# Final norm and prompt output tail: sum of squares split in two parts, output groups shared among VectorE, ScalarE and GpSimd

A Trainium2 kernel in raw Bass, reviewed for correctness before it was run.

## The reference

~~~python
import math
import jax, jax.numpy as jnp
from jax import lax
import numpy as np
D_MODEL = 2048
BATCH = 1
SEQ = 256
DEPTH = 1
DEC_BATCH = 8
DEC_SEQ = 1
PAST_LEN = 2048
PAGE_SIZE = 128
D_MIX = D_MODEL
W_LRU = D_MIX // 2
W_SSD = D_MIX - W_LRU
LRU_HEADS = 16
LRU_BLOCK = W_LRU // LRU_HEADS
LRU_C = 8.0
SSD_HEAD_DIM = 64
SSD_HEADS = W_SSD // SSD_HEAD_DIM
SSD_GROUPS = 2
SSD_HPG = SSD_HEADS // SSD_GROUPS
SSD_STATE = 128
SSD_CHUNK = 128
CONV_W = 4
SSD_CONV_DIM = W_SSD + 2 * SSD_GROUPS * SSD_STATE
IN_COLS = 2 * W_LRU + W_SSD + SSD_CONV_DIM + SSD_HEADS
D_FF = 5632
N_MOD = 9
EPS = 1e-6
kernel_name = "hymba_style_rglru_ssd_macaron_decoder_step"
def rmsnorm(x, g):
    xf = x.astype(jnp.float32)
    y = xf * lax.rsqrt(jnp.mean(xf * xf, axis=-1, keepdims=True) + EPS)
    return (y * g.astype(jnp.float32)).astype(x.dtype)
def modulate(h, shift, scale):
    return h * (1.0 + scale[:, None, :]) + shift[:, None, :]
def swiglu(h, w_up, w_down):
    g, u = jnp.split(h @ w_up, 2, axis=-1)
    return (jax.nn.silu(g) * u) @ w_down
def causal_conv(x, buf, w, b):
    T = x.shape[1]
    xp = jnp.concatenate([buf.astype(x.dtype), x], axis=1)
    y = b
    for k in range(CONV_W):
        y = y + w[k] * xp[:, k:k + T]
    return y, xp[:, xp.shape[1] - (CONV_W - 1):]
def rg_lru(x, h0, w_a, b_a, w_i, b_i, lam):
    Bsz, T, _ = x.shape
    xf = x.astype(jnp.float32)
    xb = xf.reshape(Bsz, T, LRU_HEADS, LRU_BLOCK)
    r = jax.nn.sigmoid(jnp.einsum('bthi,hij->bthj', xb, w_a).reshape(Bsz, T, W_LRU) + b_a)
    i = jax.nn.sigmoid(jnp.einsum('bthi,hij->bthj', xb, w_i).reshape(Bsz, T, W_LRU) + b_i)
    log_a = -LRU_C * r * jax.nn.softplus(-lam.astype(jnp.float32))
    a = jnp.exp(log_a)
    bt = jnp.sqrt(-jnp.expm1(2.0 * log_a)) * (i * xf)
    def combine(e1, e2):
        a1, b1 = e1
        a2, b2 = e2
        return a1 * a2, a2 * b1 + b2
    a_cum, b_cum = lax.associative_scan(combine, (a, bt), axis=1)
    h = a_cum * h0.astype(jnp.float32)[:, None, :] + b_cum
    return h, h[:, -1]
def ssd_scan(x, dt, A, Bm, Cm, h0):
    b, T = x.shape[0], x.shape[1]
    Lc = min(SSD_CHUNK, T)
    pad = (-T) % Lc
    if pad:
        padw = lambda t: jnp.pad(t, [(0, 0), (0, pad)] + [(0, 0)] * (t.ndim - 2))
        x, dt, Bm, Cm = padw(x), padw(dt), padw(Bm), padw(Cm)
    nc = (T + pad) // Lc
    G, E, P, N = SSD_GROUPS, SSD_HPG, SSD_HEAD_DIM, SSD_STATE
    x = x.reshape(b, nc, Lc, G, E, P)
    dt = dt.reshape(b, nc, Lc, G, E)
    Bm = Bm.reshape(b, nc, Lc, G, N)
    Cm = Cm.reshape(b, nc, Lc, G, N)
    dA_cs = jnp.cumsum(dt * A.reshape(G, E), axis=2)
    xdt = x * dt[..., None]
    diff = dA_cs[:, :, :, None] - dA_cs[:, :, None, :]
    causal = jnp.tril(jnp.ones((Lc, Lc), dtype=bool))[:, :, None, None]
    Lmat = jnp.exp(jnp.where(causal, diff, -jnp.inf))
    CB = jnp.einsum('bclgn,bcsgn->bclsg', Cm, Bm)
    M = CB[..., None] * Lmat
    y_diag = jnp.einsum('bclsge,bcsgep->bclgep', M, xdt)
    decay_last = jnp.exp(dA_cs[:, :, -1:] - dA_cs)
    states = jnp.einsum('bclgn,bclge,bclgep->bcgepn', Bm, decay_last, xdt)
    chunk_decay = jnp.exp(dA_cs[:, :, -1])
    def step(h, inp):
        s, d = inp
        return d[..., None, None] * h + s, h
    h_init = h0.astype(jnp.float32).reshape(b, G, E, P, N)
    hT, h_in = lax.scan(step, h_init, (jnp.moveaxis(states, 1, 0), jnp.moveaxis(chunk_decay, 1, 0)))
    h_in = jnp.moveaxis(h_in, 0, 1)
    y_off = jnp.einsum('bclgn,bcgepn,bclge->bclgep', Cm, h_in, jnp.exp(dA_cs))
    y = (y_diag + y_off).reshape(b, nc * Lc, SSD_HEADS, P)[:, :T]
    return y, hT.reshape(b, SSD_HEADS, P, N)
def hybrid_mixer(h, lru_h0, lru_buf0, ssm_h0, ssd_buf0, p):
    Bsz, T, _ = h.shape
    proj = h @ p['w_in']
    o1 = W_LRU
    o2 = o1 + W_LRU
    o3 = o2 + W_SSD
    o4 = o3 + SSD_CONV_DIM
    xl, gl, z, xbc, dt_raw = jnp.split(proj, [o1, o2, o3, o4], axis=-1)
    xl, lru_buf = causal_conv(xl, lru_buf0, p['lru_conv_w'], p['lru_conv_b'])
    hl, lru_hT = rg_lru(xl, lru_h0, p['lru_wa'], p['lru_ba'], p['lru_wi'], p['lru_bi'], p['lru_lambda'])
    out_l = hl * jax.nn.gelu(gl.astype(jnp.float32))
    xbc, ssd_buf = causal_conv(xbc, ssd_buf0, p['ssd_conv_w'], p['ssd_conv_b'])
    xbc = jax.nn.silu(xbc.astype(jnp.float32))
    xs, Bm, Cm = jnp.split(xbc, [W_SSD, W_SSD + SSD_GROUPS * SSD_STATE], axis=-1)
    dt = jax.nn.softplus(dt_raw.astype(jnp.float32) + p['ssd_dt_bias'].astype(jnp.float32))
    A = -jnp.exp(p['ssd_A_log'].astype(jnp.float32))
    xs4 = xs.reshape(Bsz, T, SSD_HEADS, SSD_HEAD_DIM)
    y, ssm_hT = ssd_scan(xs4, dt, A,
                         Bm.reshape(Bsz, T, SSD_GROUPS, SSD_STATE),
                         Cm.reshape(Bsz, T, SSD_GROUPS, SSD_STATE), ssm_h0)
    y = y + p['ssd_D'].astype(jnp.float32)[:, None] * xs4
    y = y.reshape(Bsz, T, W_SSD) * jax.nn.silu(z.astype(jnp.float32))
    y = rmsnorm(y, p['ssd_norm_g'])
    out = jnp.concatenate([out_l, y], axis=-1).astype(h.dtype) @ p['w_out']
    return out, (lru_hT, lru_buf, ssm_hT, ssd_buf)
def decoder_layer(x, c, lru_h0, lru_buf0, ssm_h0, ssd_buf0, p):
    mod = jax.nn.silu(c) @ p['w_ada'] + p['b_ada']
    sh1, sc1, g1, sh2, sc2, g2, sh3, sc3, g3 = jnp.split(mod, N_MOD, axis=-1)
    h = modulate(rmsnorm(x, p['g_ffn1']), sh1, sc1)
    x = x + 0.5 * g1[:, None, :] * swiglu(h, p['w_up1'], p['w_down1'])
    h = modulate(rmsnorm(x, p['g_mix']), sh2, sc2)
    o, new_state = hybrid_mixer(h, lru_h0, lru_buf0, ssm_h0, ssd_buf0, p)
    x = x + g2[:, None, :] * o
    h = modulate(rmsnorm(x, p['g_ffn2']), sh3, sc3)
    x = x + 0.5 * g3[:, None, :] * swiglu(h, p['w_up2'], p['w_down2'])
    return x, new_state
def setup_inputs(seed: int = 0) -> dict:
    key = jax.random.key(seed)
    ks = iter(jax.random.split(key, 48))
    f32 = jnp.float32
    nrm = lambda shape, s: jax.random.normal(next(ks), shape, f32) * s
    L = DEPTH
    u = jax.random.uniform(next(ks), (L, W_LRU), f32, 0.9, 0.999)
    a_base = u ** (1.0 / LRU_C)
    lru_lambda = jnp.log(a_base) - jnp.log1p(-a_base)
    dt0 = jnp.exp(jax.random.uniform(next(ks), (L, SSD_HEADS), f32, math.log(1e-3), math.log(1e-1)))
    ssd_dt_bias = dt0 + jnp.log(-jnp.expm1(-dt0))
    ssd_A_log = jnp.log(jax.random.uniform(next(ks), (L, SSD_HEADS), f32, 1.0, 16.0))
    return {
        'x_prompt': nrm((BATCH, SEQ, D_MODEL), 1.0),
        'x_sample': nrm((DEC_BATCH, DEC_SEQ, D_MODEL), 1.0),
        'c_prompt': nrm((BATCH, D_MODEL), 1.0),
        'c_sample': nrm((DEC_BATCH, D_MODEL), 1.0),
        'state_lru_h': nrm((L, DEC_BATCH, W_LRU), 0.5),
        'state_lru_conv': nrm((L, DEC_BATCH, CONV_W - 1, W_LRU), 1.0),
        'state_ssm': nrm((L, DEC_BATCH, SSD_HEADS, SSD_HEAD_DIM, SSD_STATE), 0.1),
        'state_ssd_conv': nrm((L, DEC_BATCH, CONV_W - 1, SSD_CONV_DIM), 1.0),
        'w_ada': nrm((L, D_MODEL, N_MOD * D_MODEL), 0.5 * D_MODEL ** -0.5),
        'b_ada': nrm((L, N_MOD * D_MODEL), 0.01),
        'g_ffn1': 1.0 + nrm((L, D_MODEL), 0.02),
        'w_up1': nrm((L, D_MODEL, 2 * D_FF), D_MODEL ** -0.5),
        'w_down1': nrm((L, D_FF, D_MODEL), D_FF ** -0.5),
        'g_mix': 1.0 + nrm((L, D_MODEL), 0.02),
        'w_in': nrm((L, D_MODEL, IN_COLS), D_MODEL ** -0.5),
        'lru_conv_w': nrm((L, CONV_W, W_LRU), CONV_W ** -0.5),
        'lru_conv_b': nrm((L, W_LRU), 0.01),
        'lru_wa': nrm((L, LRU_HEADS, LRU_BLOCK, LRU_BLOCK), LRU_BLOCK ** -0.5),
        'lru_ba': nrm((L, W_LRU), 0.01),
        'lru_wi': nrm((L, LRU_HEADS, LRU_BLOCK, LRU_BLOCK), LRU_BLOCK ** -0.5),
        'lru_bi': nrm((L, W_LRU), 0.01),
        'lru_lambda': lru_lambda,
        'ssd_conv_w': nrm((L, CONV_W, SSD_CONV_DIM), CONV_W ** -0.5),
        'ssd_conv_b': nrm((L, SSD_CONV_DIM), 0.01),
        'ssd_dt_bias': ssd_dt_bias,
        'ssd_A_log': ssd_A_log,
        'ssd_D': 1.0 + nrm((L, SSD_HEADS), 0.1),
        'ssd_norm_g': 1.0 + nrm((L, W_SSD), 0.02),
        'w_out': nrm((L, D_MIX, D_MODEL), D_MIX ** -0.5),
        'g_ffn2': 1.0 + nrm((L, D_MODEL), 0.02),
        'w_up2': nrm((L, D_MODEL, 2 * D_FF), D_MODEL ** -0.5),
        'w_down2': nrm((L, D_FF, D_MODEL), D_FF ** -0.5),
        'w_ada_f': nrm((D_MODEL, 2 * D_MODEL), 0.5 * D_MODEL ** -0.5),
        'b_ada_f': nrm((2 * D_MODEL,), 0.01),
        'g_final': 1.0 + nrm((D_MODEL,), 0.02),
    }
def reference(x_prompt, x_sample, c_prompt, c_sample, state_lru_h, state_lru_conv, state_ssm,
              state_ssd_conv, w_ada, b_ada, g_ffn1, w_up1, w_down1, g_mix, w_in, lru_conv_w,
              lru_conv_b, lru_wa, lru_ba, lru_wi, lru_bi, lru_lambda, ssd_conv_w, ssd_conv_b,
              ssd_dt_bias, ssd_A_log, ssd_D, ssd_norm_g, w_out, g_ffn2, w_up2, w_down2,
              w_ada_f, b_ada_f, g_final):
    xp, xs = x_prompt, x_sample
    bp = x_prompt.shape[0]
    dtp = x_prompt.dtype
    new_p = ([], [], [], [])
    new_s = ([], [], [], [])
    for l in range(DEPTH):
        p = {
            'w_ada': w_ada[l], 'b_ada': b_ada[l], 'g_ffn1': g_ffn1[l], 'w_up1': w_up1[l],
            'w_down1': w_down1[l], 'g_mix': g_mix[l], 'w_in': w_in[l],
            'lru_conv_w': lru_conv_w[l], 'lru_conv_b': lru_conv_b[l], 'lru_wa': lru_wa[l],
            'lru_ba': lru_ba[l], 'lru_wi': lru_wi[l], 'lru_bi': lru_bi[l],
            'lru_lambda': lru_lambda[l], 'ssd_conv_w': ssd_conv_w[l], 'ssd_conv_b': ssd_conv_b[l],
            'ssd_dt_bias': ssd_dt_bias[l], 'ssd_A_log': ssd_A_log[l], 'ssd_D': ssd_D[l],
            'ssd_norm_g': ssd_norm_g[l], 'w_out': w_out[l], 'g_ffn2': g_ffn2[l],
            'w_up2': w_up2[l], 'w_down2': w_down2[l],
        }
        xp, sp = decoder_layer(
            xp, c_prompt,
            jnp.zeros((bp, W_LRU), dtp),
            jnp.zeros((bp, CONV_W - 1, W_LRU), dtp),
            jnp.zeros((bp, SSD_HEADS, SSD_HEAD_DIM, SSD_STATE), dtp),
            jnp.zeros((bp, CONV_W - 1, SSD_CONV_DIM), dtp), p)
        xs, ss = decoder_layer(xs, c_sample, state_lru_h[l], state_lru_conv[l], state_ssm[l],
                               state_ssd_conv[l], p)
        for j in range(4):
            new_p[j].append(sp[j])
            new_s[j].append(ss[j])
    def final(x, c):
        shf, scf = jnp.split(jax.nn.silu(c) @ w_ada_f + b_ada_f, 2, axis=-1)
        return modulate(rmsnorm(x, g_final), shf, scf)
    y_prompt = final(xp, c_prompt).astype(x_prompt.dtype)
    y_sample = final(xs, c_sample).astype(x_sample.dtype)
    lru_h_prompt = jnp.stack(new_p[0]).astype(state_lru_h.dtype)
    lru_conv_prompt = jnp.stack(new_p[1]).astype(state_lru_conv.dtype)
    ssm_prompt = jnp.stack(new_p[2]).astype(state_ssm.dtype)
    ssd_conv_prompt = jnp.stack(new_p[3]).astype(state_ssd_conv.dtype)
    lru_h_sample = jnp.stack(new_s[0]).astype(state_lru_h.dtype)
    lru_conv_sample = jnp.stack(new_s[1]).astype(state_lru_conv.dtype)
    ssm_sample = jnp.stack(new_s[2]).astype(state_ssm.dtype)
    ssd_conv_sample = jnp.stack(new_s[3]).astype(state_ssd_conv.dtype)
    return (y_prompt, y_sample, lru_h_prompt, lru_conv_prompt, ssm_prompt, ssd_conv_prompt,
            lru_h_sample, lru_conv_sample, ssm_sample, ssd_conv_sample)
_drawn_inputs = setup_inputs
def setup_inputs(seed=0):
    import zlib
    import numpy as np
    out = dict(_drawn_inputs(seed))
    spreads = {}
    factors = {'g_ffn1': 8.0,
     'lru_ba': 34.135,
     'lru_bi': 8.0,
     'ssd_conv_b': 3.297,
     'ssd_D': 30.303,
     'ssd_norm_g': 64.0,
     'g_ffn2': 22.539,
     'b_ada_f': 4.318,
     'g_final': 8.594}
    for name, (base, spread) in spreads.items():
        noise = np.random.default_rng([zlib.crc32(name.encode()), seed]).standard_normal(out[name].shape)
        drawn = base * np.exp(spread * noise) if base else spread * noise
        out[name] = __import__('jax').numpy.asarray(drawn.astype(out[name].dtype))
    for name, factor in factors.items():
        out[name] = (out[name] * factor).astype(out[name].dtype)
    return out
~~~

## The kernel before

This version passed the check below.

Parts that the change does not touch are left out, as marked.

~~~python
from contextlib import ExitStack
import concourse.bass as bass
from concourse import mybir
F32 = mybir.dt.float32
F32R = mybir.dt.float32r
ALU = mybir.AluOpType
ACT = mybir.ActivationFunctionType
AX_X = mybir.AxisListType.X
P = 128
D = 2048
KD = D // P
NT = 256
NB = 8
COLS = NT + NB
FF = 5632
KF = FF // P
NCHUNK = 2
KC = KF // NCHUNK
UPS = KC // 2
QS = KD // 4
UNITS = QS * UPS
DNS = KD // 2
W = 1024
KW = W // P
NHEAD = 16
NSTATE = 128
CW = 4
CONV_C = W + 2 * 2 * NSTATE
KX = CONV_C // P
IN_COLS = 2 * W + W + CONV_C + NHEAD
EPS = 1e-6
PAIR = 256
PIECE = 4 * PAIR
CPAD = CW - 1 + NT + NB * CW
COUT = CPAD - (CW - 1)
# ... lines 36 to 38 left out
S_XBC = S_FF1 + NCHUNK * (UPS + DNS)
S_DT = S_XBC + 1
S_LRU = S_XBC + KX // 4 + 1
S_Z = S_LRU + KW // 2
S_OUT = S_Z + KW // 4
S_FF2 = S_OUT + KD // 4
S_END = S_FF2 + NCHUNK * (UPS + DNS)
Z_SLOTS = (2, 4, 5, 7)
NORM_STEPS = (S_FF1, S_XBC, S_FF2)
PIECES = {
# ... lines 49 to 52 left out
WIDE = {"full": PAIR, "down": PAIR, "dt": P}
# ... lines 54 to 75 left out
ROW_AT, ROW_COPIES, ROW_TILES, ROWS = packed(blocks_of_rows())
C_TILES = -(-(9 * KD) // P)
E_TILES = 4
OUT_BLOCKS = [
# ... lines 80 to 83 left out
C_ROWS = 16 * len([c for c in ROW_COPIES if c[2] < C_TILES])
EARLY_ROWS = 16 * len([c for c in ROW_COPIES if C_TILES <= c[2] < E_TILES])
LATE_ROWS = 16 * (len([c for c in ROW_COPIES if c[2] >= E_TILES]) + 3)
OUT_AT, OUT_COPIES, OUT_TILES, OUT_ROWS = packed(OUT_BLOCKS)
# ... lines 88 to 99 left out
def build(nc, ins, outs):
    with ExitStack() as ctx:
        def sb(name, shape, dt=F32):
            return ctx.enter_context(nc.sbuf_tensor(name, shape, dt))
        def sem(name):
            return ctx.enter_context(nc.semaphore(name))
# ... lines 106 to 183 left out
        main = ctx.enter_context(nc.psum_tensor("main", [P, 4, 512], F32))
        b4, b5, b6, b7 = (ctx.enter_context(nc.psum_tensor(f"b{n}", [P, 512], F32))
# ... lines 186 to 210 left out
        prep_turned, prep_done = sem("prep_turned"), sem("prep_done")
        st_made, st_placed = sem("st_made"), sem("st_placed")
        bc_made, d_ready, e_ready, cexp_raw, m_ready = (sem(n) for n in (
            "bc_made", "d_ready", "e_ready", "cexp_raw", "m_ready"))
        y_made, y_placed = sem("y_made"), sem("y_placed")
        gate_made, gate_taken, decay_tanh, decay_ready, sqrt_ready, hl_ready, out_l_ready, ix_ready = (
            sem(n) for n in ("gate_made", "gate_taken", "decay_tanh", "decay_ready", "sqrt_ready",
                             "hl_ready", "out_l_ready", "ix_ready"))
        col_spread, spread_done = sem("col_spread"), sem("spread_done")
        st_in = [sem(f"st_in{i}") for i in range(4)]
        st_out = [sem(f"st_out{i}") for i in range(4)]
        st_new, st_prod, st_sum = sem("st_new"), sem("st_prod"), sem("st_sum")
        z_tanh, sz_ready = sem("z_tanh"), sem("sz_ready")
        out_turned, out_rows_ready, stored = sem("out_turned"), sem("out_rows_ready"), sem("stored")
        y_turned, y_ready, ys_made, ys_ready = sem("y_turned"), sem("y_ready"), sem("ys_made"), sem("ys_ready")
        scaled, shift_made, shift_copied = sem("scaled"), sem("shift_made"), sem("shift_copied")
        h_captured, xdt_ready = sem("h_captured"), sem("xdt_ready")
        w_up = [ins[n][0].rearrange("(k p) n -> p k n", p=P) for n in ("w_up1", "w_up2")]
        w_down = [ins[n][0].rearrange("(k p) n -> p k n", p=P) for n in ("w_down1", "w_down2")]
        w_in = ins["w_in"][0].rearrange("(k p) n -> p k n", p=P)
        w_out = ins["w_out"][0].rearrange("(k p) n -> p k n", p=P)
        w_ada = ins["w_ada"][0].rearrange("(k p) n -> p k n", p=P)
        w_ada_f = ins["w_ada_f"].rearrange("(k p) n -> p k n", p=P)
        ssm_in = ins["state_ssm"][0].rearrange("b (t q) p n -> t (q p) b n", q=2)
        ssm_out = outs["ssm_sample"][0].rearrange("b (t q) p n -> t (q p) b n", q=2)
        def rows_of(name):
            a = ins[name]
            flat = {1: "a -> (a)", 2: "a b -> (a b)", 3: "a b c -> (a b c)",
                    4: "a b c d -> (a b c d)"}[len(a.shape)]
            return (a if len(a.shape) == 1 else a.rearrange(flat)).rearrange("(r p) -> r p", p=P)
        def smallcol(name, n, at=0):
# ... lines 242 to 266 left out
        LAST_E, LAST_O = e, o
        GAP_STEPS = (S_XBC, S_FF2)
# ... lines 269 to 297 left out
        group_at.update({38: range(37, 39), 40: range(39, 40)})
        assert [n for u in sorted(group_at) for n in group_at[u]] == list(range(40))
        slot_landed, stream_landed = [32] * 4, []
        for n in range(40):
            slot_landed[n % 4] += 16 if stream(n)[0] is None else 32
            stream_landed.append(slot_landed[n % 4])
        E_DT = [g[4] for g in plan if g[0] == "dt"][0]
        XBC_AT = [(g[1], g[4], g[5]) for g in plan if g[0] == "xbc"]
        Z_AT = [(g[1], g[4], g[5]) for g in plan if g[0] == "z"]
        XL_AT = [(g[1], g[4]) for g in plan if g[0] == "lru"]
        DRAIN_GL = [g[5] for g in plan if g[0] == "lru"][0]
        N1 = QS * 5
        N2 = N1 + KD + 1
        S_LAST = S_END - DNS
        GROUPS = [(g, c) for g in range(4) for c in range(2)]
        PIECE_KIND = {"up": "full", "down": "down", "dt": "dt", "xbc": "full", "lru": "full",
                      "z": "full", "out": "full"}
        def turns(seg):
            for i in range(seg[2]):
                yield i, i == seg[2] - 1
        def at_step(seg, i, k):
            kind, s0_, _, per, e0, o0, _ = seg
            s = i * per + (s0_ + k)
            if kind == "down":
                return s, i * (per // 2) + (e0 + (k + 1) // 2), i * (per // 2) + (o0 + k // 2), k % 2
            return s, i * per + (e0 + k), i * per + (o0 + k), 0
        def last_kind(n):
            return PIECE_KIND[plan[n + 1][0]] if n + 1 < len(plan) else None
        def differs(n):
            return last_kind(n) != PIECE_KIND[plan[n][0]]
        def unit_source(seg, i, k, j):
# ... lines 329 to 377 left out
        def row_copies(eng, copies, landed):
            for name, r, tile, at, m in copies:
                dst = rowbuf[at:at + m, tile, :] if tile < E_TILES else latebuf[at:at + m, tile - E_TILES, :]
                eng.dma_start(dst, rows_of(name)[r:r + m, :]).then_inc(landed, 16)
        def y_bank(n):
            return b4[:, :] if n % 5 == 2 else main[:, (0, 1, None, 2, 3)[n % 5], :]
        def item_place(n):
            q, i = n // 4, n % 4
            return 4 * (q // 2) + i, slice(4 * (q % 2), 4 * (q % 2) + 4)
        FIRST_PIECES = {3: (1, 2, 3)}
        LATE_COPIES = [c for c in ROW_COPIES if c[2] >= E_TILES]
# ... lines 389 to 394 left out
        def _(sp):
            def ada_load(a):
                vec, k = divmod(a, KD)
                sp.wait_ge(ada_used, a - 3)
                if vec >= SHF:
                    src = w_ada_f[:, k, (vec - SHF) * D:(vec - SHF + 1) * D]
                else:
                    src = w_ada[:, k, vec * D:(vec + 1) * D]
                sp.dma_start(ada[:, k % 4, :], src).then_inc(ada_landed[k % 4], 16)
            row_copies(sp, [c for c in ROW_COPIES if c[2] < C_TILES], c_rows)
            for i in range(8):
                for v in range(2):
                    sp.dma_start(quarter_slot(i)[:, v], quarter_columns(0, i, v)).then_inc(
                        (ada_landed, first_landed)[i // 4][i % 4], 16)
            for u in range(UNITS):
                if u == 2:
                    sp.wait_ge(rows_turned, 2 + KD // 2)
                n = u - 4
                if 0 <= n < 40:
                    sp.wait_ge(ada_used, n + (5 if n >= 4 else 1))
                    q, i = stream(n)
                    if q is None:
                        sp.dma_start(ada[:, n % 4, :], w_ada[:, i, G1 * D:(G1 + 1) * D]).then_inc(ada_landed[n % 4], 16)
                    else:
                        for v in range(2):
                            sp.dma_start(quarter_slot(n % 4)[:, v], quarter_columns(q, i, v)).then_inc(ada_landed[n % 4], 16)
                if u >= 4:
                    sp.wait_ge(lo_done, 2 * u - 6)
                for g, src in enumerate(quarter_unit(u)):
                    dst = raw[:, u % 4, g * PIECE:(g + 1) * PIECE].rearrange("p (k n) -> p k n", k=4)
                    sp.dma_start(dst, src).then_inc((w_landed, u_landed)[g][u % 4], 16)
                if u % 4 == 2:
                    for a in loads_at.get(u // 4, ()):
                        ada_load(a)
            for n, seg in enumerate(plan):
                kind, s_first, _, per, _, _, what = seg
                for i, _ in turns(seg):
                    for k in range(per):
                        s = at_step(seg, i, k)[0]
                        for j in range(4):
                            sp.wait_ge(lo_done, s * 8 + (2 * j - 6))
                            wide = WIDE[PIECE_KIND[kind]]
                            nk = sum(PIECES[PIECE_KIND[kind]][2 * j:2 * j + 2])
                            dst = raw[:, j, 0:nk * wide].rearrange("p (k n) -> p k n", n=wide)
                            sp.dma_start(dst, unit_source(seg, i, k, j)).then_inc(w_landed[j], 16)
                            for a in loads_at.get(s, ()):
                                if j != (2 if s >= S_XBC and s < S_FF2 else (0, 1, 1, 2)[a % 4]):
                                    continue
                                if a == G3 * KD:
                                    sp.wait_ge(h_ready, 3 * KD)
                                    sp.wait_ge(stored, 16 * (len(OUT_COPIES) + 1))
                                ada_load(a)
            for q in range(4):
                sp.wait_ge(y_ready, 2 * q + 2)
                sp.dma_start(outs["y_prompt"][0].rearrange("(c p) n -> p c n", p=P)[:, :, q * 512:(q + 1) * 512],
                             yrows[:, :, q * 512:(q + 1) * 512]).then_inc(stored, 16)
            sp.wait_ge(ys_ready, 1)
            sp.dma_start(outs["y_sample"].rearrange("b s (t p) -> (b s t) p", p=P),
                         ysrow[:, :]).then_inc(stored, 16)
            for i in range(4):
                sp.wait_ge(st_out[i], 16 * 4)
            sp.wait_ge(stored, 16 * (len(OUT_COPIES) + 1 + 5))
        @block.gpsimd
        def _(pool):
            ch = Chain(pool, pool_chain)
            ch.link(pool.memset(ident[:, :], 0.0))
            ch.link(pool.affine_select(out=ident[:, :], in_=ident[:, :], compare_op=ALU.not_equal,
                                       fill=1.0, base=0, pattern=[[-1, P]], channel_multiplier=1))
            ch.link(pool.memset(ones[:, :], 1.0))
# ... lines 464 to 520 left out
                pool.tensor_copy(outcol[:, OUT_AT["lru_h_prompt"] + 2 * q:OUT_AT["lru_h_prompt"] + 2 * q + 2],
                                 rec[:, :, NT - 1])
                dst = outcol[:, OUT_AT["lru_h_sample"]:OUT_AT["lru_h_sample"] + NB * KW].rearrange(
                    "p (b t) -> p t b", t=KW)
                pool.tensor_copy(dst[:, 2 * q:2 * q + 2, :], rec[:, :, NT:COLS]).then_inc(h_captured, 1)
            pool.wait_ge(samp_placed, 2)
            for n in range(16):
                sample_item(n)
                if n % 4 == 1:
                    capture(6 + n // 4)
                    if n // 4 < 2:
                        history(8 + n // 4)
                    if n // 4:
                        capture_h(n // 4 - 1)
            capture_h(3)
        @block.scalar
        def _(act):
            ch = Chain(act, act_chain)
            A = nc.scalar.activation
            def hi_piece(s, m, kind):
                v = s * 8 + m
                act.wait_ge((u_landed if s < UPS and m % 2 else w_landed)[m // 2], s * 16 + 16)
                if v >= 4:
                    act.wait_ge(piece_used, v - 3)
                A(split_view(w_hi, m, kind), raw_piece(m, kind), ACT.Copy).then_inc(hi_done, 1)
            def pieces_ahead(s, j, kind, nxt):
                for m in (2 * j + 3, 2 * j + 4):
                    if m == 3 and s in NORM_STEPS or s == S_OUT and m < 8:
                        continue
                    if m < 8:
                        hi_piece(s, m, kind)
                    elif nxt is not None:
                        hi_piece(s + 1, m - 8, nxt)
            def ada_copy(vec):
                act.wait_ge(ada_used, vec * KD + KD)
                A((gap_sum if vec == SC3 else ada_sum)[:, :], (b7 if vec == G1 else b4)[:, :], ACT.Copy).then_inc(ada_copied, 1)
            def quarter_copy(q):
                act.wait_ge(ada_used, 8 + UPS * q if q == 0 else 8 + UPS * (q - 1) + 8)
                A(ada_sum[:, 0:PAIR], b4[:, 0:PAIR], ACT.Copy).then_inc(ada_copied, 1)
            def quarter_hi(q, inserts):
                ks = slice(4 * q, 4 * q + 4)
                act.wait_ge(aff_ready, 5 * q + 1)
                A(h_hi[:, ks, NT:COLS], samp[:, ks, :], ACT.Copy).then_inc(hhi_ready, 1)
                for kk in range(4):
                    act.wait_ge(aff_ready, 5 * q + 2 + kk)
# ... lines 566 to 569 left out
            def norm_std(n, width):
                act.wait_ge(sumsq_spread, n)
                A(rstd[:, :], b6[:, 0:COLS], ACT.Sqrt, bias=eps[:, 0:1], scale=1.0 / width).then_inc(std_ready, 1)
            def norm_hi(shift, a0, s, inserts):
                for k in range(KD):
# ... lines 575 to 577 left out
                    if k == 0:
                        act.wait_ge(aff_ready, a0 + 2)
                        A(h_hi[:, :, NT:COLS], samp[:, :, :], ACT.Copy).then_inc(hhi_ready, 1)
                    if k in inserts:
                        hi_piece(s, inserts[k], "full")
# ... lines 583 to 588 left out
            for b in range(KD // 2):
                act.wait_ge(xs_placed, 1)
                act.wait_ge(rows_placed, 3 + b)
                if b >= 2:
                    act.wait_ge(square_added, b - 1)
                A((part, part2)[b % 2][:, :, :], x[:, 2 * b:2 * b + 2, :], ACT.Square).then_inc(square_made, 1)
            norm_std(1, D)
            quarter_copy(0)
            hi_piece(0, 0, "full")
            quarter_hi(0, FIRST_PIECES)
            def conv_first(idx):
                step, par, before = pair_of_conv(idx)
                r = idx % 2
                act.wait_ge(piece_used, 8 * step + (8 if par else 4))
                if idx < 2:
                    act.wait_ge(mix_init, 1)
# ... lines 605 to 607 left out
                A(cin[:, r, :, CW - 1:SAMP0], main[:, 2 * par:2 * par + 2, 0:NT], ACT.Copy)
                A(windows(r)[:, :, :, CW - 1], main[:, 2 * par:2 * par + 2, NT:COLS], ACT.Copy).then_inc(drained[par], 1)
                act.wait_ge(drained[par], before + 1)
                act.wait_ge(hist_ready, idx + 1)
                if idx:
                    act.wait_ge(conv_ready, 2 * idx)
                for j in range(2):
                    w, b = conv_params(idx, j)
                    A(cfull[:, j, :], cin[:, r, j, 0:COUT], ACT.Identity, bias=b,
                      scale=w(0)).then_inc(conv0_ready, 1)
            def xbc_silu(idx):
                act.wait_ge(conv_ready, 2 * (idx + 1))
# ... lines 620 to 656 left out
            def act_tasks(kind, t, j):
# ... lines 658 to 707 left out
                if kind == "lru":
# ... lines 709 to 712 left out
                    if j == 3:
# ... lines 714 to 719 left out
                        for h in range(2):
                            by = lam2[:, 0, 2 * t + h:2 * t + h + 1]
                            act.wait_ge(decay_ready, 2 * t + h + 1)
                            A(th[:, 0, h, :], th[:, 0, h, :], ACT.Tanh, bias=by, scale=by).then_inc(decay_tanh, 1)
                        act.wait_ge(decay_tanh, 2 * (t + 1))
                        A(th[:, 0, :, :], th[:, 0, :, :], ACT.Sqrt, scale=0.25).then_inc(sqrt_ready, 1)
                if (kind == "lru" and j == 0 and t) or (kind == "z" and u == 0):
                    q = t - 1 if kind == "lru" else 3
# ... lines 728 to 733 left out
                if kind == "z" and u in Z_SLOTS:
                    p_ = Z_SLOTS.index(u)
                    par = p_ % 2
                    act.wait_ge(piece_used, 8 * Z_AT[p_ // 2][0] + (8 if par else 4))
                    act.wait_ge(out_l_ready, 4)
                    if p_:
                        act.wait_ge(sz_ready, p_)
                    A(silu_g[:, :, :], main[:, 2 * par:2 * par + 2, 0:COLS], ACT.Tanh, scale=0.5).then_inc(z_tanh, 1)
                if kind == "z" and u == 7:
                    for m in (3, 4, 5):
                        hi_piece(S_OUT, m, "full")
                    norm_std(3, W)
                    for k in range(KW):
                        act.wait_ge(aff_ready, N2 + k + 1)
                        A(h_hi[:, KW + k, :], xbc[:, k, :], ACT.Copy).then_inc(hhi_ready, 1)
                        if k in (3, 6):
                            hi_piece(S_OUT, 6 if k == 3 else 7, "full")
                if kind == "out":
                    if u == 2:
                        act.wait_ge(out_turned, 2)
                        A(outrow[:, 0:4, :], b5[:, :].rearrange("p (a n) -> p a n", n=P), ACT.Copy)
                        A(outrow[:, 4, :], b6[:, 0:P], ACT.Copy).then_inc(out_rows_ready, 1)
                        act.wait_ge(out_rows_ready, 1)
                        for name, r, tile, at, m in OUT_COPIES:
# ... lines 758 to 767 left out
            for u in range(UNITS):
# ... lines 769 to 776 left out
                if q == 0:
                    act.wait_ge(piece_used, 2 * u + 1)
                    A(acc_g[:, two, :], main[:, 0:2, 0:COLS], ACT.Copy).then_inc(drained[0], 1)
                    act.wait_ge(piece_used, 2 * u + 2)
                    A(acc_u[:, two, :], main[:, 2:4, 0:COLS], ACT.Copy).then_inc(drained[1], 1)
                if pair == 9 and q < QS - 1:
                    quarter_hi(q + 1, {})
# ... lines 784 to 793 left out
            for n, seg in enumerate(plan):
                kind, s_first, count, per, _, _, what = seg
                nxt = last_kind(n)
                for i, last in turns(seg):
                    for k in range(per):
                        s, e_, o_, par = at_step(seg, i, k)
                        follows = nxt if last and k == per - 1 else PIECE_KIND[kind]
                        for j in range(4):
                            if s == S_OUT - 1 and j == 3:
                                for t in range(KW):
                                    if t % 4 == 0:
                                        act.wait_ge(piece_used, 8 * S_OUT - 3 + t // 4)
                                    A(h_hi[:, t, :], out_l[:, t, :], ACT.Copy).then_inc(hhi_ready, 1)
                            pieces_ahead(s, j, PIECE_KIND[kind], follows)
                            if kind == "up" and j == 1:
                                act.wait_ge(piece_used, s * 8 + 4)
                                act.wait_ge(drained[1], o_)
                                A(silu_g[:, :, :], main[:, 0:2, 0:COLS], ACT.Silu).then_inc(drained[0], 1)
                            if j == 1 and s in vec_ends:
                                ada_copy(vec_ends[s])
                            if kind not in ("up", "down"):
                                act_tasks(kind, what or 0, j)
                            if j == 3 and S_LAST <= s < S_LAST + 4:
                                g = s - S_LAST
                                act.wait_ge(shift_made, g + 1)
                                A(shift_row[:, g * 512:(g + 1) * 512], b5[:, :], ACT.Copy).then_inc(shift_copied, 1)
                if kind == "down" and what[0] == 0 and what[1] == 1 and plan[n + 1][0] == "xbc":
                    hi_piece(S_XBC, 3, "full")
                    norm_std(2, D)
                    norm_hi(SH2, N1, S_XBC, {})
            act.wait_ge(sumsq_spread, 5)
            A(rstd[:, 0:2 + NB], b6[:, 0:2 + NB], ACT.Sqrt, bias=eps[:, 0:1], scale=1.0 / D).then_inc(std_ready, 1)
            act.wait_ge(y_turned, len(GROUPS) + 1)
            A(ysrow[:, :], b7[:, 0:P], ACT.Copy).then_inc(ys_ready, 1)
        @block.vector
        def _(dve):
            ch = Chain(dve, dve_chain)
            TT, TS, STT = dve.tensor_tensor, dve.tensor_scalar, dve.scalar_tensor_tensor
            def lo_piece(s, m, kind):
                v = s * 8 + m
                dve.wait_ge(hi_done, v + 1)
                TT(split_view(w_lo, m, kind), raw_piece(m, kind),
                   split_view(w_hi, m, kind).bitcast(F32), ALU.subtract).then_inc(lo_done, 1)
            def pieces_ahead(s, j, kind, nxt):
                for m in (2 * j + 3, 2 * j + 4):
                    if m == 3 and s in NORM_STEPS:
                        continue
                    if m == 10 and s + 1 in NORM_STEPS or s == S_OUT and m < 8:
# ... lines 842 to 855 left out
            def quarter_place(q):
# ... lines 857 to 863 left out
                ins_.then_inc(mod_ready, 1)
            def quarter_gain(q, scaled_ahead=False):
                ks = slice(4 * q, 4 * q + 4)
                dve.wait_ge(mod_ready, q + 1)
# ... lines 868 to 874 left out
            def quarter_aff(q, kks=range(4)):
                if q:
                    dve.wait_ge(h_ready, 4 * q)
                for kk in kks:
                    k = 4 * q + kk
                    STT(ntile[:, kk, :], x[:, k, 0:NT], gain[:, k, 0:1], rstd[:, 0:NT],
                        ALU.mult, ALU.mult).then_inc(aff_ready, 1)
            def quarter_lo(q, inserts, aff_between=False):
                ks = slice(4 * q, 4 * q + 4)
                dve.wait_ge(hhi_ready, 5 * q + 1)
# ... lines 885 to 934 left out
            def add_branch(vec, s, par, before, n0, squares, ends=False):
                dve.wait_ge(piece_used, s)
                ps = main[:, 2 * par:2 * par + 2, :]
                for h in range(2):
                    xt = x[:, n0 + h:n0 + h + 1, 0:NT]
                    STT(xt, ps[:, h:h + 1, 0:NT], mods[:, vec, n0 + h:n0 + h + 1, 0:1].rearrange("p a b -> p (a b)"),
                        xt, ALU.mult, ALU.add)
                xs = x[:, n0:n0 + 2, :]
                TT(part[:, :, NT:COLS], ps[:, :, NT:COLS], mods[:, vec, n0:n0 + 2, 1:9],
                   ALU.mult).then_inc(drained[par], 1)
                dve.wait_ge(drained[par], before + 1)
                ch.link(TT(xs[:, :, NT:COLS], xs[:, :, NT:COLS], part[:, :, NT:COLS], ALU.add))
                if ends:
                    TT(part2[:, :, :], xs, xs, ALU.mult).then_inc(sumsq_ready, 1)
                elif squares:
                    ch.link(TT(part2[:, :, :], xs, xs, ALU.mult))
                    ch.link(TT(sumsq[:, :, :], sumsq[:, :, :], part2[:, :, :], ALU.add))
                if vec == G3 and squares:
                    if n0 == KD - 2:
                        dve.memset(part2[:, 0, 0:1], 0.0).then_inc(sumsq_ready, 1)
                    for h in range(2):
                        v = x[:, n0 + h, 0:NT]
                        last = TS(v, v, gain[:, n0 + h, 0:1], None, ALU.mult)
                    last.then_inc(scaled, 1)
            def place(b):
                bank = (b5, b6)[b % 2]
                dve.wait_ge(rows_turned, b + 1)
                if b == 0:
                    ins_ = dve.tensor_copy(small[:, 0:C_TILES * P], bank[:, 0:C_TILES * P])
                elif b == 1:
                    ins_ = dve.tensor_copy(small[:, C_TILES * P:E_TILES * P], bank[:, 0:(E_TILES - C_TILES) * P])
                elif b < 2 + KD // 2:
                    k = 2 * (b - 2)
                    ins_ = dve.tensor_copy(x[:, k:k + 2, 0:NT], bank[:, :].rearrange("p (k n) -> p k n", k=2))
                elif b == 2 + KD // 2:
# ... lines 970 to 974 left out
            def add_square(b):
                dve.wait_ge(square_made, b + 1)
                ins_ = TT(sumsq[:, :, :], sumsq[:, :, :], (part, part2)[b % 2][:, :, :], ALU.add)
                ins_.then_inc(sumsq_ready if b == KD // 2 - 1 else square_added, 1)
                if b < KD // 2 - 1:
                    dve.wait_ge(square_added, b + 1)
# ... lines 981 to 1079 left out
            def dve_tasks(kind, t, j, s, o_, e_):
# ... lines 1081 to 1202 left out
                if kind == "z" and u == 7:
# ... lines 1204 to 1209 left out
                    dve.tensor_reduce(sumsq[:, 0, NT:COLS], samp[:, 0:KW, :].rearrange("p t b -> p b t"),
                                      AX_X, ALU.add).then_inc(sumsq_ready, 1)
                    for m in (3, 4, 5):
                        lo_piece(S_OUT, m, "full")
# ... lines 1214 to 1267 left out
            for n, seg in enumerate(plan):
# ... lines 1269 to 1276 left out
                if kind == "down":
                    dve.wait_ge(act_ready, NCHUNK * UPS * what[0] + UPS * (what[1] + 1))
                if kind == "up" and what == (1, 0):
                    for i in range(4):
                        dve.wait_ge(st_out[i], 16 * 4)
                    dve.wait_ge(stored, 16 * (len(OUT_COPIES) + 1))
                for i, last in turns(seg):
                    for k in range(per):
                        s, e_, o_, par = at_step(seg, i, k)
                        follows = nxt if last and k == per - 1 else PIECE_KIND[kind]
                        for j in range(4):
# ... lines 1288 to 1295 left out
                            if kind == "up" and j == 3:
                                f, c = what
                                pair, done = i, i + NCHUNK * UPS * f + UPS * c
                                dve.wait_ge(piece_used, s * 8 + 8)
                                dve.wait_ge(drained[0], e_ + 1)
                                dve.wait_ge(act_ready, done)
                                TT(part[:, :, :], silu_g[:, :, :], main[:, 2:4, 0:COLS],
                                   ALU.mult).then_inc(drained[1], 1)
                                dve.wait_ge(drained[1], o_ + 1)
                                hi = act_hi[:, 2 * pair:2 * pair + 2, :]
                                ch.link(TS(hi, part[:, :, :], 1.0, None, ALU.mult))
                                TT(act_lo[:, 2 * pair:2 * pair + 2, :], part[:, :, :], hi.bitcast(F32),
                                   ALU.subtract).then_inc(act_ready, 1)
                            if kind == "down" and j == 3:
                                n0 = 2 * (i * per + k)
                                add_branch((G1, G3)[what[0]], s * 8 + 8, par, (e_, o_)[par], n0, squares, squares and n0 == KD - 2 and what[0] == 0)
                            if kind not in ("up", "down"):
                                dve_tasks(kind, what or 0, j, s, o_, e_)
                if kind == "down" and squares and what[0] == 0:
                    lo_piece(S_XBC, 2, "full")
                    norm(2, SH2, N1, KD, S_XBC, {6: 3})
            ch.link(TT(samp[:, :, :], x[:, :, NT:COLS], gain[:, :, 1:9], ALU.mult))
            dve.wait_ge(std_ready, 5)
            ch.link(dve.reciprocal(rstd[:, 0:2 + NB], rstd[:, 0:2 + NB]))
            dve.wait_ge(shift_copied, 4)
            for n, (g, c) in enumerate(GROUPS):
                dve.wait_ge(y_turned, n + 1)
                cols = slice(g * 512, (g + 1) * 512)
                STT(yrows[:, c, cols], y_bank(n), rstd[:, c:c + 1], shift_row[:, cols],
                    ALU.mult, ALU.add).then_inc(y_ready, 1)
                if n == 1:
                    ch.link(TT(samp[:, :, :], samp[:, :, :],
                               rstd[:, 2:2 + NB].unsqueeze(1).to_broadcast([P, KD, NB]), ALU.mult))
                    ysamp = part[:, 0, 0:P].rearrange("p (b k) -> p k b", k=KD)
                    TT(ysamp, samp[:, :, :], mods[:, SHF, :, 1:9], ALU.add).then_inc(ys_made, 1)
        @block.tensor
        def _(pe):
            MM = nc.tensor.matmul
            def turn(out, src):
                return nc.tensor.transpose(out, src, ident[:, :])
            def column_to_rows(out, col, stop=True):
                return MM(out, col.to_broadcast([P, P]), ident[:, :], is_transpose=True, start=True, stop=stop)
            def turn_part(out, src, rows=P):
                return MM(out, src, ident[0:rows, 0:rows], start=True, stop=True)
            def ada_product(a):
# ... lines 1341 to 1378 left out
            def sumsq_total(n):
                pe.wait_ge(sumsq_ready, n)
                MM(b6[:, 0:COLS], ones[:, :], sumsq[:, 0, :], start=True, stop=False)
                MM(b6[:, 0:COLS], ones[:, :], sumsq[:, 1, :], start=False, stop=True).then_inc(sumsq_spread, 1)
            def sums_and_products(n, step):
                gap = products_at.get(step, ())
                MM(b6[:, 0:COLS], ones[:, :], sumsq[:, 0, :], start=True, stop=False)
                MM(b6[:, 0:COLS], ones[:, :], sumsq[:, 1, :], start=False, stop=False)
                for a in gap[:1]:
                    ada_product(a)
                pe.wait_ge(sumsq_ready, n)
                MM(b6[:, 0:COLS], ones[:, :], part2[:, 0, :], start=False, stop=False)
                MM(b6[:, 0:COLS], ones[:, :], part2[:, 1, :], start=False, stop=True).then_inc(sumsq_spread, 1)
                for a in gap[1:]:
                    ada_product(a)
            def piece(s, m, kind, par, at, h_base=None, act_base=None, before=None, in_act=False):
                pe.wait_ge(lo_done, s * 8 + (m + 1))
                if before:
                    pe.wait_ge(drained[par], before)
                wide = WIDE[kind]
                total = KD if kind == "full" else sum(PIECES[kind])
# ... lines 1400 to 1627 left out
            for n, seg in enumerate(plan):
# ... lines 1629 to 1639 left out
                for i, last in turns(seg):
                    for k in range(per):
                        s, e_, o_, par = at_step(seg, i, k)
                        for j in range(4):
# ... lines 1644 to 1660 left out
                            if j == 2 and S_LAST <= s < S_LAST + 4:
                                g = s - S_LAST
                                pe.wait_ge(mod_ready, SHF + 3)
                                if g:
                                    pe.wait_ge(shift_copied, g)
                                for q in range(4):
                                    last_mm = column_to_rows(b5[:, q * P:(q + 1) * P], mods[:, SHF, 4 * g + q, 0:1])
                                last_mm.then_inc(shift_made, 1)
                if kind == "down" and what == (0, NCHUNK - 1):
                    sums_and_products(2, S_XBC)
            def y_group(n):
                g, c = GROUPS[n]
                pe.wait_ge(scaled, 2 * g + 2)
                if n in (0, 1):
                    pe.wait_ge(drained[0], LAST_E)
                if n == 2:
                    pe.wait_ge(mod_ready, SCF + 3)
                if n in (3, 4):
                    pe.wait_ge(drained[1], LAST_O)
                if n >= 5:
                    pe.wait_ge(y_ready, n - 4)
                for i in range(4):
                    last = turn(y_bank(n)[:, i * P:(i + 1) * P], x[:, 4 * g + i, c * P:(c + 1) * P])
                last.then_inc(y_turned, 1)
            for n in range(3):
                y_group(n)
            pe.wait_ge(sumsq_ready, 5)
            for c in range(2):
                for h in range(2):
                    MM(b6[:, c:c + 1], sumsq[:, h, c * P:(c + 1) * P], ones[:, 0:1], start=h == 0, stop=h == 1)
            for h in range(2):
                last = MM(b6[:, 2:2 + NB], ones[:, :], sumsq[:, h, NT:COLS], start=h == 0, stop=h == 1)
            last.then_inc(sumsq_spread, 1)
            for n in range(3, len(GROUPS)):
                y_group(n)
            pe.wait_ge(ys_made, 1)
            turn(b7[:, 0:P], part[:, 0, 0:P]).then_inc(y_turned, 1)
_INS = ["x_prompt", "x_sample", "c_prompt", "c_sample", "state_lru_h", "state_lru_conv", "state_ssm",
        "state_ssd_conv", "w_ada", "b_ada", "g_ffn1", "w_up1", "w_down1", "g_mix", "w_in", "lru_conv_w",
        "lru_conv_b", "lru_wa", "lru_ba", "lru_wi", "lru_bi", "lru_lambda", "ssd_conv_w", "ssd_conv_b",
        "ssd_dt_bias", "ssd_A_log", "ssd_D", "ssd_norm_g", "w_out", "g_ffn2", "w_up2", "w_down2",
        "w_ada_f", "b_ada_f", "g_final"]
_OUTS = [("y_prompt", (1, NT, D)), ("y_sample", (NB, 1, D)), ("lru_h_prompt", (1, 1, W)),
         ("lru_conv_prompt", (1, 1, CW - 1, W)), ("ssm_prompt", (1, 1, NHEAD, 64, NSTATE)),
         ("ssd_conv_prompt", (1, 1, CW - 1, CONV_C)), ("lru_h_sample", (1, NB, W)),
         ("lru_conv_sample", (1, NB, CW - 1, W)), ("ssm_sample", (1, NB, NHEAD, 64, NSTATE)),
         ("ssd_conv_sample", (1, NB, CW - 1, CONV_C))]
def kernel(**inputs):
# ... lines 1709 to 1714 left out
    for name in _INS:
        a = _np.ascontiguousarray(inputs[name])
        arrays[f"in_{name}"] = a
        ins[name] = nc.dram_tensor(f"in_{name}", a.shape, _mybir.dt.from_np(a.dtype), kind="ExternalInput").ap()
    for name, shape in _OUTS:
        outs[name] = nc.dram_tensor(f"out_{name}", shape, _mybir.dt.float32, kind="ExternalOutput").ap()
# ... lines 1721 to 1724 left out
~~~

## The change

The change shortens the serial tail after the second feed-forward block. The sum of squares for the final norm is accumulated in `b6` in two steps: the finished `sumsq` goes in early, and the squares of the last column pair go straight from `part2`, without a last add on VectorE. Two of the eight prompt output groups leave VectorE: ScalarE scales them by `rstd` out of PSUM and GpSimd adds the shift row. The new semaphores `rstd_ready`, `y_scaled` and `y_added` carry the hand-offs, and the store queue counts both paths.

~~~diff
--- before.py
+++ after.py
@@ -222,8 +222,9 @@
         st_new, st_prod, st_sum = sem("st_new"), sem("st_prod"), sem("st_sum")
         z_tanh, sz_ready = sem("z_tanh"), sem("sz_ready")
         out_turned, out_rows_ready, stored = sem("out_turned"), sem("out_rows_ready"), sem("stored")
         y_turned, y_ready, ys_made, ys_ready = sem("y_turned"), sem("y_ready"), sem("ys_made"), sem("ys_ready")
+        rstd_ready, y_scaled, y_added = sem("rstd_ready"), sem("y_scaled"), sem("y_added")
         scaled, shift_made, shift_copied = sem("scaled"), sem("shift_made"), sem("shift_copied")
         h_captured, xdt_ready = sem("h_captured"), sem("xdt_ready")
         w_up = [ins[n][0].rearrange("(k p) n -> p k n", p=P) for n in ("w_up1", "w_up2")]
         w_down = [ins[n][0].rearrange("(k p) n -> p k n", p=P) for n in ("w_down1", "w_down2")]
@@ -309,8 +310,9 @@
         N1 = QS * 5
         N2 = N1 + KD + 1
         S_LAST = S_END - DNS
         GROUPS = [(g, c) for g in range(4) for c in range(2)]
+        BY_SCALAR = (3, 6)
         PIECE_KIND = {"up": "full", "down": "down", "dt": "dt", "xbc": "full", "lru": "full",
                       "z": "full", "out": "full"}
         def turns(seg):
             for i in range(seg[2]):
@@ -444,9 +446,11 @@
                                     sp.wait_ge(h_ready, 3 * KD)
                                     sp.wait_ge(stored, 16 * (len(OUT_COPIES) + 1))
                                 ada_load(a)
             for q in range(4):
-                sp.wait_ge(y_ready, 2 * q + 2)
+                sp.wait_ge(y_ready, 2 * q + 2 - len([n for n in BY_SCALAR if n < 2 * q + 2]))
+                if q:
+                    sp.wait_ge(y_added, len([n for n in BY_SCALAR if n < 2 * q + 2]))
                 sp.dma_start(outs["y_prompt"][0].rearrange("(c p) n -> p c n", p=P)[:, :, q * 512:(q + 1) * 512],
                              yrows[:, :, q * 512:(q + 1) * 512]).then_inc(stored, 16)
             sp.wait_ge(ys_ready, 1)
             sp.dma_start(outs["y_sample"].rearrange("b s (t p) -> (b s t) p", p=P),
@@ -532,8 +536,14 @@
                         history(8 + n // 4)
                     if n // 4:
                         capture_h(n // 4 - 1)
             capture_h(3)
+            for i, n in enumerate(BY_SCALAR):
+                g, c = GROUPS[n]
+                cols = slice(g * 512, (g + 1) * 512)
+                pool.wait_ge(y_scaled, i + 1)
+                pool.wait_ge(shift_copied, 4)
+                pool.tensor_tensor(yrows[:, c, cols], yrows[:, c, cols], shift_row[:, cols], ALU.add).then_inc(y_added, 1)
         @block.scalar
         def _(act):
             ch = Chain(act, act_chain)
             A = nc.scalar.activation
@@ -822,8 +832,13 @@
                     norm_std(2, D)
                     norm_hi(SH2, N1, S_XBC, {})
             act.wait_ge(sumsq_spread, 5)
             A(rstd[:, 0:2 + NB], b6[:, 0:2 + NB], ACT.Sqrt, bias=eps[:, 0:1], scale=1.0 / D).then_inc(std_ready, 1)
+            act.wait_ge(rstd_ready, 1)
+            for n in BY_SCALAR:
+                g, c = GROUPS[n]
+                act.wait_ge(y_turned, n + 1)
+                A(yrows[:, c, g * 512:(g + 1) * 512], y_bank(n), ACT.Copy, scale=rstd[:, c:c + 1]).then_inc(y_scaled, 1)
             act.wait_ge(y_turned, len(GROUPS) + 1)
             A(ysrow[:, :], b7[:, 0:P], ACT.Copy).then_inc(ys_ready, 1)
         @block.vector
         def _(dve):
@@ -949,10 +964,8 @@
                 elif squares:
                     ch.link(TT(part2[:, :, :], xs, xs, ALU.mult))
                     ch.link(TT(sumsq[:, :, :], sumsq[:, :, :], part2[:, :, :], ALU.add))
                 if vec == G3 and squares:
-                    if n0 == KD - 2:
-                        dve.memset(part2[:, 0, 0:1], 0.0).then_inc(sumsq_ready, 1)
                     for h in range(2):
                         v = x[:, n0 + h, 0:NT]
                         last = TS(v, v, gain[:, n0 + h, 0:1], None, ALU.mult)
                     last.then_inc(scaled, 1)
@@ -1307,19 +1320,22 @@
                                 TT(act_lo[:, 2 * pair:2 * pair + 2, :], part[:, :, :], hi.bitcast(F32),
                                    ALU.subtract).then_inc(act_ready, 1)
                             if kind == "down" and j == 3:
                                 n0 = 2 * (i * per + k)
-                                add_branch((G1, G3)[what[0]], s * 8 + 8, par, (e_, o_)[par], n0, squares, squares and n0 == KD - 2 and what[0] == 0)
+                                add_branch((G1, G3)[what[0]], s * 8 + 8, par, (e_, o_)[par], n0, squares, squares and n0 == KD - 2)
                             if kind not in ("up", "down"):
                                 dve_tasks(kind, what or 0, j, s, o_, e_)
                 if kind == "down" and squares and what[0] == 0:
                     lo_piece(S_XBC, 2, "full")
                     norm(2, SH2, N1, KD, S_XBC, {6: 3})
             ch.link(TT(samp[:, :, :], x[:, :, NT:COLS], gain[:, :, 1:9], ALU.mult))
             dve.wait_ge(std_ready, 5)
-            ch.link(dve.reciprocal(rstd[:, 0:2 + NB], rstd[:, 0:2 + NB]))
+            dve.reciprocal(rstd[:, 0:2 + NB], rstd[:, 0:2 + NB]).then_inc(rstd_ready, 1)
+            dve.wait_ge(rstd_ready, 1)
             dve.wait_ge(shift_copied, 4)
             for n, (g, c) in enumerate(GROUPS):
+                if n in BY_SCALAR:
+                    continue
                 dve.wait_ge(y_turned, n + 1)
                 cols = slice(g * 512, (g + 1) * 512)
                 STT(yrows[:, c, cols], y_bank(n), rstd[:, c:c + 1], shift_row[:, cols],
                     ALU.mult, ALU.add).then_inc(y_ready, 1)
@@ -1681,17 +1697,23 @@
                     pe.wait_ge(y_ready, n - 4)
                 for i in range(4):
                     last = turn(y_bank(n)[:, i * P:(i + 1) * P], x[:, 4 * g + i, c * P:(c + 1) * P])
                 last.then_inc(y_turned, 1)
+            def last_sums(src, first):
+                for c in range(2):
+                    for h in range(2):
+                        MM(b6[:, c:c + 1], src[:, h, c * P:(c + 1) * P], ones[:, 0:1],
+                           start=first and c == 0 and h == 0, stop=False)
+                for h in range(2):
+                    last = MM(b6[:, 2:2 + NB], ones[:, :], src[:, h, NT:COLS],
+                              start=False, stop=h == 1 and not first)
+                return last
+            pe.wait_ge(scaled, KD // 2 - 1)
+            last_sums(sumsq, True)
             for n in range(3):
                 y_group(n)
             pe.wait_ge(sumsq_ready, 5)
-            for c in range(2):
-                for h in range(2):
-                    MM(b6[:, c:c + 1], sumsq[:, h, c * P:(c + 1) * P], ones[:, 0:1], start=h == 0, stop=h == 1)
-            for h in range(2):
-                last = MM(b6[:, 2:2 + NB], ones[:, :], sumsq[:, h, NT:COLS], start=h == 0, stop=h == 1)
-            last.then_inc(sumsq_spread, 1)
+            last_sums(part2, False).then_inc(sumsq_spread, 1)
             for n in range(3, len(GROUPS)):
                 y_group(n)
             pe.wait_ge(ys_made, 1)
             turn(b7[:, 0:P], part[:, 0, 0:P]).then_inc(y_turned, 1)
~~~

## The check

The check is the build for the chip, then a run in the instruction-level simulator with its race detector on. The run must end, and the outputs must be finite and agree with the reference within bounds. The ways it can end:

A. it passes
B. a data race: two accesses to the same memory (SBUF, PSUM or DRAM) that nothing orders, a PSUM bank conflict among them
C. a semaphore race: a wait that different increments can meet, or an increment or clear that is not ordered with a wait and can change what the wait sees
D. deadlock or hang: instructions wait on each other for ever, whether the build finds the cycle, the simulator stops, or the run times out
E. NaN or inf turns up in an output or on the way
F. wrong values: finite, but they differ from the reference by more than the check allows
G. a read of memory that was never written or still holds another tile's data, or an access out of bounds
H. the build refuses the kernel: no space, an operand or instruction that the hardware rules do not allow, or a check of the builder such as low-precision accumulation
I. the chip stops the program with an error

## The review, before the run

**Least trusted: the last `add_branch` of the second feed-forward.** With `and what[0] == 0` removed, `ends` is now true at `n0 == 14` of G3. The code there runs `TT(part2[:, :, :], xs, xs, ALU.mult).then_inc(sumsq_ready, 1)` and then enters `if vec == G3 and squares`. That block rewrites `x[:, 14, 0:NT]` and `x[:, 15, 0:NT]` in place with `TS(v, v, gain..., ALU.mult)`.

The square reads exactly those bytes, and VectorE does not wait on `sumsq_ready` or on a chain link between the two. Before the change, the square and the `sumsq` add were both `ch.link`ed, so the read had completed before `TS`. The first feed-forward also uses `ends`, but no in-place write of `x` follows there.

In-order streaming should keep the values right. Whether the race detector accepts a same-engine write after read is the question.

The passing kernel guards this kind of hazard with VectorE waits on VectorE's own counts:
- `dve.wait_ge(act_ready, done)` stands before `part` is rewritten.
- The `act_ready` wait at the head of each "down" segment does the same before `part` is reused.
- `dve.wait_ge(h_ready, 4 * q)` appears to do so for `ntile`, although the increment is in hidden lines.

No visible place in the old version leaves such a pair unguarded. That points to a detector that wants completion to be observed.

**`b6` accumulation.** Only the first matmul has `start=True`. It writes all 128 partitions, so it clears the written bits of the whole bank. Column 1 and columns 2:10 then overwrite on first touch and add afterwards. The Trainium skill's PSUM page describes this idiom. The `part2` pass has no start and adds everywhere. Safe.

**`sumsq` read early.** `scaled >= 7` means branches n0 = 0..12 are done, each with a linked add. Branch 14 no longer writes `sumsq`. Safe.

**`b6` reuse.** PE now writes it before the `mod_ready` wait of `y_group(2)`. `scaled` already implies that the final gain is in place and that the earlier norm was consumed. Safe.

**`sumsq_ready`.** The memset's increment is gone and the square's takes its place, so the fifth count remains. `part2` is complete when PE reads it.

**Output banks.** Groups 0..7 use main0, main1, b4, main2, main3, main0, main1, b4. VectorE's `y_ready` now counts groups 0, 1, 2, 4, 5, 7. Groups 5, 6 and 7 wait for 1, 2 and 3, which are still groups 0, 1 and 2. Groups 3 and 6 are not overwritten later. Safe.

**Store counts.** For q = 0..3 the `y_ready` waits are 2, 3, 5, 6, and the `y_added` waits are none, 1, 1, 2. These cover every group stored. Each semaphore has one incrementing engine.

**ScalarE and GpSimd path.** ScalarE waits for `rstd_ready` and `y_turned` at 4 and 7. GpSimd waits for `y_scaled` and for `shift_copied` at 4, and touches SBUF only. If `yrows` overlays older storage, the PE and VectorE signals order the earlier users.

**Progress.** Sqrt leads to the reciprocal, then `rstd_ready`, then ScalarE. PE needs only VectorE's groups 0..2 to refill banks, and `ys_made` comes after group 1. No cycle.

**Operands and numerics.** Copy with a per-partition `scale` pointer is a normal ACTIVATE operand. The fp32 multiply followed by the add matches the old expression up to rounding. Three more semaphores should fit.

Chances: A 0.36, B 0.54, C 0.02, D 0.02, E 0.01, F 0.02, G 0.01, H 0.02, I 0.00.

Forecast: B.

## The result

The version failed with a data race.

~~~text
RaceCondition: Single-core race (core 0)
WRITE(x) without proper synchronization with prior op READ(x) which is DVE instruction #1633, but this WRITE is only synchronized with DVE instructions through #1632.
Prior Instruction I-7777 : DVE TensorTensor wait:S[dve_chain]>=257 out=[dt.float32@part2_set:[[528, 128], [1, 528]]] in=[dt.float32@x_set+3696:[[4224, 128], [1, 528]], dt.float32@x_set+3696:[[4224, 128], [1, 528]]] op=AluOpType.mult  update:S[sumsq_ready]++1
Current Instruction I-7778 : DVE TensorScalarPtr out=[dt.float32@x_set+3696:[[4224, 128], [1, 256]]] in=[dt.float32@x_set+3696:[[4224, 128], [1, 256]], dt.float32@gain_set+126:[[144, 128], [1, 1]]] op0=AluOpType.mult reverse0=False op1=AluOpType.bypass reverse1=False apply_transpose=False is_tensor_scalar_addr=False is_scalar_tensor_tensor=False is_tensor_tensor_scan=False negate_second_output=False 
~~~

## The repair

A later version passed the same check. Against the failing version:

~~~diff
--- before.py
+++ after.py
@@ -959,18 +959,20 @@
                    ALU.mult).then_inc(drained[par], 1)
                 dve.wait_ge(drained[par], before + 1)
                 ch.link(TT(xs[:, :, NT:COLS], xs[:, :, NT:COLS], part[:, :, NT:COLS], ALU.add))
                 if ends:
                     TT(part2[:, :, :], xs, xs, ALU.mult).then_inc(sumsq_ready, 1)
                 elif squares:
                     ch.link(TT(part2[:, :, :], xs, xs, ALU.mult))
                     ch.link(TT(sumsq[:, :, :], sumsq[:, :, :], part2[:, :, :], ALU.add))
                 if vec == G3 and squares:
+                    if n0 == KD - 2:
+                        dve.wait_ge(sumsq_ready, 5)
                     for h in range(2):
                         v = x[:, n0 + h, 0:NT]
                         last = TS(v, v, gain[:, n0 + h, 0:1], None, ALU.mult)
                     last.then_inc(scaled, 1)
             def place(b):
                 bank = (b5, b6)[b % 2]
                 dve.wait_ge(rows_turned, b + 1)
                 if b == 0:
                     ins_ = dve.tensor_copy(small[:, 0:C_TILES * P], bank[:, 0:C_TILES * P])
~~~

## Why

The race lies between two VectorE instructions in the last `add_branch` of the second feed-forward.

The change dropped `and what[0] == 0` from the call, so `ends` became `squares and n0 == KD - 2` for both feed-forwards. In the G3 branch with `n0` = 14, VectorE now takes `TT(part2[:, :, :], xs, xs, ALU.mult).then_inc(sumsq_ready, 1)`. That path has no `ch.link`. The next block, `if vec == G3 and squares`, goes straight to `last = TS(v, v, gain[:, n0 + h, 0:1], None, ALU.mult)`, which overwrites the columns that the square reads.

The message fits by arithmetic:
- One `x` tile is 264 elements wide (`COLS` = 256 + 8), so `x_set+3696` is 14 × 264, the start of tile 14.
- The prior instruction reads 528 elements from there, which is tiles 14 and 15, and writes `part2`. Its only update is `S[sumsq_ready]++1`.
- The current instruction writes 256 elements from the same start. Its operand `gain_set+126` is 14 × 9, because the `gain` row of 144 holds 16 entries of 9. It is therefore the `TS` with `h` = 0 in the branch with `n0` = 14.

The square carries `wait:S[dve_chain]>=257`. This agrees with the linked `TT` on the sample columns of `xs` just before it, and with the statement that the write is ordered with VectorE only through #1632. The square is #1633. Nothing on VectorE waits for its completion before the `TS`; the printed `TS` shows no wait at all.

Before the change this branch took the `elif squares` path. There the square and the add into `sumsq` were both passed to `ch.link`, so the read had completed before the `TS`. The body of `Chain` is left out; the printed chain wait and the earlier passing run support this reading of it. In the first feed-forward `ends` was already true, but the G3 block does not run for G1, so the unlinked square was harmless there.

The repair adds `if n0 == KD - 2:` and `dve.wait_ge(sumsq_ready, 5)` ahead of the `TS` loop. The square supplies the fifth increment, the one that PE awaits with `pe.wait_ge(sumsq_ready, 5)`. VectorE therefore holds both `TS` instructions until the square is complete. The square stands earlier in the same queue, so the wait cannot block itself. The wait orders the read before the write, so it cures the race and does not merely silence the check. Only the last pair needs it, because every earlier G3 pair still takes the linked path.

The repair has no other lines. The two-part sum in `b6`, the ScalarE and GpSimd groups and the new store counts stand unchanged in the version that passed, so none of them caused this failure.

The message names one conflict. A second report for tile 15, which the `h` = 1 `TS` overwrites, would be expected by the same reasoning but was not run. `ch.link` on the square, with the `sumsq_ready` increment on a later instruction, would be another candidate. That was not run either.

## On a chip

The evidence does not show harm on a chip. The Trainium skill's VectorE page reports stale reads when one Vector instruction reads what the previous one wrote, but it measures no case of one instruction overwriting what the instruction before it reads. From the code, the square reads tile 14 before tile 15, so the first `TS` would have to write while the square still had more than half of its elements to read to damage it; that looks unlikely, but it is an inference and no run shows it.

## The review in hindsight

The forecast was right in letter and in place. The deciding step was to follow the changed call argument into `add_branch` and see that the `ends` path replaces two linked instructions with one that only raises `sumsq_ready`, while the in-place `TS` on the same `x` tiles comes next. Asking why the first feed-forward could use the same path safely closed the gap: "no in-place write of `x` follows there".

The doubt that remained was whether the detector accepts program order on one engine. The review leaned on the passing kernel's own habits, such as `dve.wait_ge(act_ready, done)` before `part` is rewritten, and that inference held. No real flaw stands out. The places it called safe, the `b6` accumulation, the bank reuse and the store counts, are unchanged in the version that passed.

## What to carry to other kernels

When a change sends a case down a branch written for another caller, check what runs after that branch for the new caller, above all in-place writes of what the branch reads. An increment at the end of an instruction orders nothing on its own engine until that engine waits for it or for something that follows from it; this detector rejected a write that followed a read in the same VectorE queue. When linked steps are removed to save time, list every later instruction that depended on the link, including those that only overwrite an input.
